# A change to a kernel

A Trainium2 kernel in raw Bass. Each change is traced through the code before it is run; then its result is given, and at the end why.

## The inputs

From the reference program:

~~~python
D_MODEL = 2048
BATCH = 1
SEQ = 256
DEPTH = 2
HEAD_DIM = 128
ROT_DIM = HEAD_DIM // 4
ROPE_THETA = 500000.0
NORM_EPS = 1e-6
DIL_GROUPS = ((128, 1), (512, 4), (2048, 16))
A_SLOTS = D_MODEL // 512
A_HEADS = A_SLOTS * len(DIL_GROUPS)
A_WIDTH = A_SLOTS * HEAD_DIM
B_Q_HEADS = D_MODEL // 256
B_KV_HEADS = B_Q_HEADS // 4
B_HALF_WINDOW = 128
B_WIDTH = B_Q_HEADS * HEAD_DIM
C_HEADS = D_MODEL // 256
C_DK = 128
C_DV = 128
C_WIDTH = C_HEADS * C_DV
C_CHUNK = 64
N_BRANCHES = 3
SPLIT_SIZES = (
    3 * A_HEADS * HEAD_DIM,
    A_WIDTH,
    B_Q_HEADS * HEAD_DIM,
    B_KV_HEADS * HEAD_DIM,
    B_KV_HEADS * HEAD_DIM,
    B_WIDTH,
    C_HEADS * C_DK,
    C_HEADS * C_DK,
    C_HEADS * C_DK,
    C_HEADS * C_DV,
    C_WIDTH,
    N_BRANCHES * D_MODEL,
)
IN_COLS = sum(SPLIT_SIZES)
kernel_name = "hybrid_dilated_window_hgrn2_encoder"
_drawn_inputs = setup_inputs
def setup_inputs(seed: int = 0) -> dict:
    key = jax.random.key(seed)
    ks = jax.random.split(key, 12)
    f32 = jnp.float32
    def dense(k, shape, fan_in):
        return jax.random.normal(k, shape, f32) * (fan_in ** -0.5)
    return {
        "x": jax.random.normal(ks[0], (BATCH, SEQ, D_MODEL), f32),
        "pre_norm": 1.0 + 0.05 * jax.random.normal(ks[1], (DEPTH, D_MODEL), f32),
        "post_norm": 1.0 + 0.05 * jax.random.normal(ks[2], (DEPTH, D_MODEL), f32),
        "w_in": dense(ks[3], (DEPTH, D_MODEL, IN_COLS), D_MODEL),
        "sink_logits": 0.5 * jax.random.normal(ks[4], (DEPTH, B_Q_HEADS), f32),
        "hgrn_lower_bounds": 0.5 * jax.random.normal(ks[5], (DEPTH, C_HEADS * C_DK), f32),
        "hgrn_norm": 1.0 + 0.05 * jax.random.normal(ks[6], (DEPTH, C_WIDTH), f32),
        "w_branch_a": dense(ks[7], (DEPTH, A_WIDTH, D_MODEL), A_WIDTH),
        "w_branch_b": dense(ks[8], (DEPTH, B_WIDTH, D_MODEL), B_WIDTH),
        "w_branch_c": dense(ks[9], (DEPTH, C_WIDTH, D_MODEL), C_WIDTH),
        "w_out": dense(ks[10], (DEPTH, D_MODEL, D_MODEL), D_MODEL),
    }
def setup_inputs(seed=0):
    import zlib
    import numpy as np
    out = dict(_drawn_inputs(seed))
    spreads = {}
    factors = {'sink_logits': 8.0}
    for name, (base, spread) in spreads.items():
        noise = np.random.default_rng([zlib.crc32(name.encode()), seed]).standard_normal(out[name].shape)
        drawn = base * np.exp(spread * noise) if base else spread * noise
        out[name] = __import__('jax').numpy.asarray(drawn.astype(out[name].dtype))
    for name, factor in factors.items():
        out[name] = (out[name] * factor).astype(out[name].dtype)
    return out
~~~

## The kernel

This version passes the check below. Parts that the changes do not touch are left out, as marked.

~~~python
from collections import namedtuple
from contextlib import ExitStack
import numpy as np
import concourse.bass as bass
from concourse import mybir
ALU = mybir.AluOpType
ACT = mybir.ActivationFunctionType
AX = mybir.AxisListType
F32 = mybir.dt.float32
F32R = mybir.dt.float32r
BF16 = mybir.dt.bfloat16
U8 = mybir.dt.uint8
P = 128
D = 2048
T = 256
MT = T // P
DEPTH = 2
KT = D // P
CW = 512
QK = 4
TILE = QK * CW
EPS = 1e-6
HD = 128
ROT = HD // 4
HALF = ROT // 2
THETA = 500000.0
SCALE = float(HD) ** -0.5
NEG = -1e30
GROUPS = ((128, 1), (512, 4), (2048, 16))
NG = len(GROUPS)
assert GROUPS[0][1] == 1 and all(dil % MT == 0 for _, dil in GROUPS[1:])
A_COLS = T + (NG - 1) * P
MASK_COLS = A_COLS + T
SLOTS = D // 512
BQ = D // 256
BKV = BQ // 4
BWIN = 128
CH = D // 256
LEVELS = 8
TINY = 1e-18
LN_TINY = float(-np.log(TINY))
CHUNKS = [("rope_qa", g, KT) for g in range(NG)] + [("rope_ka", g, KT) for g in range(NG)]
# ... lines 43 to 50 left out
STEP_OF = []
STEPS = []
# ... lines 53 to 55 left out
NSTEPS = len(STEPS)
OUT0 = len(CHUNKS) - 4
STEPS[STEP_OF[OUT0]:STEP_OF[OUT0 + 2]] = [(OUT0 + i, q) for i in range(2) for q in range(3)] + [(OUT0, 3), (OUT0 + 1, 3)]
ENDS = {_s: _c for _s, (_c, _q) in enumerate(STEPS) if _q == CHUNKS[_c][2] // QK - 1}
def end_of(kind, i):
    c = [n for n, x in enumerate(CHUNKS) if x[:2] == (kind, i)][0]
    return STEP_OF[c] + CHUNKS[c][2] // QK - 1
TURNED = [c for c, x in enumerate(CHUNKS) if x[0].startswith("rope") or x[0] in ("c_q", "c_zf", "c_zb")]
ROPED = [c for c in TURNED if CHUNKS[c][0].startswith("rope")]
MERGES = [c for c, x in enumerate(CHUNKS) if x[0].startswith("merge")]
A_UNITS = SLOTS * MT
B_UNITS = BKV * MT
UNITS = [end_of("v_a", NG - 1) + 2 + 2 * u for u in range(A_UNITS)]
UNITS += [end_of("rope_kv", 0) + 5 + 2 * u for u in range(B_UNITS)]
TURN_A = UNITS[A_UNITS - 1] + 9
TURN_B = [UNITS[-1] + 6, UNITS[-1] + 8]
REC = [TURN_B[1] + 2 + 15 * u for u in range(4)]
FIRST_LEVEL = 7
TILE_COLS = 32
BLOCK_AT = {2: (-3, -2, -1, 0), 6: (-3, -2, -1, 0), 7: (0,)}
KEEPS_AHEAD = {4: (1,), 5: (2,)}
KEEPS_BEHIND = {3: (-1, 0), 7: (3, 4), 8: (5, 6)}
Z_A_END = end_of("z_a", 3)
TURN_C = [REC[0] + 20, REC[1] + 19, REC[3] + 5, REC[3] + FIRST_LEVEL + 12]
SPLIT_C = [REC[3] + 1, REC[3] + 3, TURN_C[2] + 2, TURN_C[3] + 2]
assert SPLIT_C[0] > Z_A_END + 1
LANDING = 4
ROUNDED = 3
assert NSTEPS % LANDING == 0
SP_EXTRA = TURN_C[3] + 3 + LANDING
assert TURN_C[3] + 2 < end_of("z_c", 0) and SP_EXTRA + 6 < STEP_OF[CHUNKS.index(("out", 0, KT))]
APART_AT = 6
MASKS_AT = 7
PART_AT = [10, 12, 14, 16]
TOTAL = DEPTH * NSTEPS
assert STEP_OF[1] == LANDING and NSTEPS - STEP_OF[OUT0 + 3] == LANDING
X_TILES = [(0, 0), (1, 0), (0, 1), (1, 1), (2, 0), (2, 1), (3, 0), (3, 1)]
X_LAST = [(p, m) for m in range(MT) for p in range(4)]
WARM = 11
SILUS = [c for c, x in enumerate(CHUNKS) if x[0].startswith("gate") or x[0] == "c_q"]
SPLIT = 1280
PIECE = D // 4
PARAMS = KT + CH + BQ + DEPTH * CH + 1
def build(nc, W, X, X_TURNED, CONST, MASKS, LMASKS, PAR, POST, OUT):
    out_v = OUT.rearrange("b (m p) d -> p (b m) d", p=P)
    x_v = X.rearrange("b (m p) d -> p (b m) d", p=P)
    with ExitStack() as ctx:
        def sb(name, shape, dt=F32):
            return ctx.enter_context(nc.sbuf_tensor(name, shape, dt))
        def sem(name):
            return ctx.enter_context(nc.semaphore(name))
# ... lines 107 to 126 left out
        probsT = wide[:, 1028:2052]
        scores_a = [scores[:, b * A_COLS:(b + 1) * A_COLS] for b in range(2)]
        probsT_a = [probsT[:, b * A_COLS:(b + 1) * A_COLS] for b in range(2)]
        const = sb("const", [P, P + MT * ROT * 2])
        par = sb("par", [P, PARAMS])
        masks = sb("masks", [P, MT, MASK_COLS], BF16)
        lmasks = sb("lmasks", [P, LEVELS - 1, P], U8)
        lbs = sb("lbs", [P, 8, CH])
        small = sb("small", [P, 64])
        small2 = sb("small2", [P, 64])
        half_neg = sb("half_neg", [P, 1])
        warm = sb("warm", [P, P])
        extra = sb("extra", [P, 4, 512])
        def piece(at, shape, dt=F32):
            n = int(np.prod(shape))
            v = arena[:, at * K1 // 4: at * K1 // 4 + n]
            if len(shape) == 2:
                return v.rearrange("p (a b) -> p a b", b=shape[1])
            if len(shape) == 3:
                return v.rearrange("p (a b c) -> p a b c", b=shape[1], c=shape[2])
            return v
# ... lines 148 to 160 left out
        PI = piece(40, [2, 512])
        RX = piece(44, [2, 512])
        EQ = piece(48, [4, 512])
        S_diag = piece(56, [4, P])
# ... lines 165 to 204 left out
        acc = [ctx.enter_context(nc.psum_tensor(f"acc{i}", [P, MT * CW], F32)) for i in range(2)]
        side = [ctx.enter_context(nc.psum_tensor(f"side{i}", [P, MT * CW], F32)) for i in range(2)]
        accv = [a[:, :].rearrange("p (m c) -> p m c", m=MT) for a in acc]
        def acc_of(layer, c):
            return (layer + c) % 2
# ... lines 210 to 219 left out
        masks_landed = sem("masks_landed")
# ... lines 221 to 224 left out
        pe_step = sem("pe_step")
        dve_chain, pool_chain = sem("dve_chain"), sem("pool_chain")
        names = """acc_free0 acc_free1 x_landed
            x_squared x_rstd_ready apart_landed x_turned xT_hi_ready xT_ready
            staged roped turned tanhed scored masked probs probs_turned probs_copied attended
            normed branch_turned branch_hi branch_lo lb_ready rec_prep rec_exp logs_ready mixed grams
            decays scanned kept taken rec_out rec_squared rec_rstd_ready rec_y gated summed out_half out_squared out_summed
            out_rstd x_new parted_hi parted_lo""".split()
        PerLayer = namedtuple("PerLayer", names)
        of_layer = [PerLayer(*[sem(f"{n}_{layer}") for n in names]) for layer in range(DEPTH)]
        flat = lambda v: v.rearrange("p h t -> p (h t)")
        turns = [(TURN_A, gate_a, 4, aT_hi[:, :, :], aT_lo[:, :, :], None, flat(ab_turned))]
        for r in range(2):
# ... lines 238 to 248 left out
        TURN_AT = {t[0]: n for n, t in enumerate(turns)}
        def split_at(s):
            return SPLIT_C.index(s) + 3 if s in SPLIT_C else TURN_AT.get(s - 2) if s - 2 not in TURN_C else None
# ... lines 252 to 264 left out
        def halves(v, level):
            w = v.rearrange("p (n two l) -> p n two l", two=2, l=1 << level)
            return w[:, :, 0, :], w[:, :, 1, :]
        def apart(v):
            return v.rearrange("p (t m) -> p m t", m=MT)
        def unit(u):
            if u < A_UNITS:
                h, m = divmod(u, MT)
                q = [apart(qaT[:, g * SLOTS + h, :])[:, m] for g in range(NG)]
                k = [apart(kaT[:, g * SLOTS + h, :]) for g in range(NG)]
                return q, [k[0]] + [v[:, m] for v in k[1:]], m
            kv, m = divmod(u - A_UNITS, MT)
            q = [qbT[:, 4 * kv + i, m * P:(m + 1) * P] for i in range(4)]
            return q, [kbT[:, kv, :]] * 4, m
        def key_tiles(u):
            if u < A_UNITS:
                return [(t * P, 0, t) for t in range(MT)] + [(T + (g - 1) * P, g, u % MT) for g in range(1, NG)]
            return [(257 * i + t * P, i, t) for i in range(4) for t in range(MT)]
        LAST = len(UNITS) - 1
        def attended_at(u):
            return UNITS[u] + (5 if u < A_UNITS or u == LAST else 3)
        def rec_views(u):
            g, j = u // 2, 2 * (u % 2)
            flat = lambda v: v[:, j:j + 2, :].rearrange("p h t -> p (h t)")
            return flat(cq[g]), cz_both[g][:, :, j * T:(j + 2) * T], cv[g], gate_c[g], 4 * g + j, j
        def grams_at(s):
            last = [(u, s - 1 - REC[u] - FIRST_LEVEL) for u in range(4)]
            return [(u, l + i) for u, l in last if l in BLOCK_AT for i in BLOCK_AT[l]]
        def keys(l):
            return (EQ[:, 1], EQ[:, 2], wide[:, 512:1024], extra[:, 3], extra[:, 0])[(l + 1) % 5]
        def decayed_q(l):
            return (S_off_flat, EQ[:, 3], extra[:, 1], extra[:, 2])[l % 4]
        def gram_bank(l):
            n = (l + 1) % 4
            return side[n // 2][:, n % 2 * 512:n % 2 * 512 + 512]
        def met(l, part):
            of = part * TILE_COLS
            if l == LEVELS - 2:
                return of, (1 - of // 64) * 64, 64
            if l == LEVELS - 3:
                return of, (part ^ 1) * TILE_COLS, TILE_COLS
            return of, of, TILE_COLS
        def crossed(v, first, apart_by, level, step=1):
            w = v.rearrange("p a b -> p (a b)") if len(v.shape) == 3 else v
            n, length = 512 >> (level + 1), 1 << level
            at = w[:, first:first + 1]
            return bass.AP(at.tensor, at.offset, [at.ap[0], [apart_by, 2], [2 * length, n], [step, length]])
        def parted(dst, src, i):
            cols = slice(4 * i, 4 * i + 4)
            return (dst[:, cols, :].rearrange("p k (m t) -> p k m t", m=MT),
                    src[:, cols, :].rearrange("p k (t m) -> p k m t", m=MT).bitcast(F32))
        def tile_of(v, tile):
            p, m = tile
            return v[:, m, p * PIECE:(p + 1) * PIECE]
        def x_bank(n):
            return side[n % 4 // 2][:, n % 2 * 512:n % 2 * 512 + 512]
        def turn_x(pe, S, n):
            p, m = X_TILES[n]
            if n >= 4:
                pe.wait_ge(S.xT_ready, 4 * (n - 3))
            for i in range(4):
                k = 4 * p + i
                ins = pe.transpose(x_bank(n)[:, i * P:(i + 1) * P], x_sb[:, m, k * P:(k + 1) * P], ident)
            ins.then_inc(S.x_turned, 1)
        def split_x_hi(act, S, n):
            p, m = X_TILES[n]
            act.wait_ge(S.x_turned, n + 1)
            for i in range(4):
                k = 4 * p + i
                act.activation(xT_hi[:, k, m * P:(m + 1) * P], x_bank(n)[:, i * P:(i + 1) * P], ACT.Copy,
                               scale=pre_gain[:, k:k + 1]).then_inc(S.xT_hi_ready, 1)
        def split_x_lo(dve, S, n):
            p, m = X_TILES[n]
            cols = slice(m * P, (m + 1) * P)
            dve.wait_ge(S.xT_hi_ready, 4 * n + 4)
            for i in range(4):
                k = 4 * p + i
                dve.scalar_tensor_tensor(out=xT_lo[:, k, cols], in0=x_bank(n)[:, i * P:(i + 1) * P],
                                         scalar=pre_gain[:, k:k + 1], in1=xT_hi[:, k, cols].bitcast(F32),
                                         op0=ALU.mult, op1=ALU.subtract).then_inc(S.xT_ready, 1)
        def half_tile(g, n):
            return W[g][n * P // 2:(n + 1) * P // 2].rearrange("a (b c) -> (a b) c", b=2)
        def first_gain(p, i):
            return x_turned_in[:, p, QK * T + i:QK * T + i + 1]
        def split_first_hi(act, p):
            act.wait_ge(x_turned_landed[p], 16)
            for i in range(QK):
                act.activation(xT_hi[:, QK * p + i, :], x_turned_in[:, p, i * T:(i + 1) * T], ACT.Copy,
                               scale=first_gain(p, i)).then_inc(of_layer[0].xT_hi_ready, 1)
        def split_first_lo(dve, p):
            for i in range(QK):
                k = QK * p + i
                dve.wait_ge(of_layer[0].xT_hi_ready, k + 1)
                dve.scalar_tensor_tensor(out=xT_lo[:, k, :], in0=x_turned_in[:, p, i * T:(i + 1) * T],
                                         scalar=first_gain(p, i), in1=xT_hi[:, k, :].bitcast(F32), op0=ALU.mult,
                                         op1=ALU.subtract).then_inc(of_layer[0].xT_ready, 1)
        def times_landed(g):
            return g // LANDING + (g % LANDING >= 2)
        def w_hi_of(act, g):
            return act.activation(w_hi[:, g % ROUNDED, :], raw[:, g % LANDING, :], ACT.Copy)
        def w_lo_of(eng, g, cols):
            return eng.tensor_tensor(w_lo[:, g % LANDING, cols], raw[:, g % LANDING, cols], w_hi[:, g % ROUNDED, cols].bitcast(F32),
                                     ALU.subtract)
        DVE_COLS, POOL_COLS = slice(0, SPLIT), slice(SPLIT, TILE)
        def evacuated(eng, S, c):
            if c in TURNED:
                eng.wait_ge(S.staged, TURNED.index(c) + 1)
            else:
                eng.wait_ge((S.acc_free0, S.acc_free1)[c % 2], len([x for x in range(c % 2, c + 1, 2) if x not in TURNED]))
        with nc.Block() as block:
            @block.sync
            def _(sp):
                def weights(g):
                    sp.dma_start(raw[:, g % LANDING, :], W[g]).then_inc(w_landed[g % LANDING], 16)
                def x_turned_of(p):
                    sp.dma_start(x_turned_in[:, p, :], X_TURNED[p]).then_inc(x_turned_landed[p], 16)
                def x_of(m):
                    sp.dma_start(x_sb[:, m, :], x_v[:, m, :]).then_inc(x_in[m], 16)
                def store(layer, order, n):
                    sp.wait_ge(of_layer[layer].x_new, n + 1)
                    sp.dma_start(tile_of(out_v, order[n]), tile_of(x_sb, order[n])).then_inc(x_stored, 16)
                x_turned_of(0)
                sp.dma_start(raw[:, 0, 2 * CW:], half_tile(0, 1)).then_inc(w0_landed[1], 16)
                x_turned_of(1)
                for n in range(2):
                    cols = slice(2 * n * CW, 2 * (n + 1) * CW)
                    sp.dma_start(raw[:, 1, cols], half_tile(1, n)).then_inc(w1_landed[n], 16)
                x_turned_of(2)
                weights(2)
                x_turned_of(3)
                sp.dma_start(par[:, :], PAR[0]).then_inc(par_landed, 16)
                sp.dma_start(const[:, :], CONST).then_inc(const_landed, 16)
                weights(3)
                x_of(0)
                for layer in range(DEPTH):
                    S = of_layer[layer]
                    for s in range(NSTEPS):
                        g = layer * NSTEPS + s + LANDING
                        if g < TOTAL:
                            sp.wait_ge(pe_step, g - LANDING + 1)
                            weights(g)
                        if layer == 0 and s == 0:
                            x_of(1)
                        if layer == 0 and s == 1:
                            sp.dma_start(y[:, 0, 0:MT * MASK_COLS], MASKS).then_inc(masks_landed, 16)
                        if layer == 0 and s == 2:
                            sp.dma_start(y[:, 1, 0:(LEVELS - 1) * P], LMASKS).then_inc(masks_landed, 16)
                        if s == APART_AT:
                            sp.wait_ge(S.x_rstd_ready, 1)
                            for i in range(MT):
                                part = slice(i * P // MT, (i + 1) * P // MT)
                                for m in range(MT):
                                    sp.dma_start(apart_pair[part, m], rstd_pair[m:P:MT, i]).then_inc(S.apart_landed, 16)
                        if layer and s == 0:
                            for n in range(6, 8):
                                store(layer - 1, X_TILES, n)
                        p = s + LANDING - SP_EXTRA
                        if 0 <= p < 4:
                            if p == 0:
                                sp.wait_ge(S.branch_lo, 7)
                                if layer:
                                    sp.wait_ge(x_stored, 128 * layer)
                            cols = slice(p * PIECE, (p + 1) * PIECE)
                            sp.dma_start(x_sb[:, :, cols], (out_v if layer else x_v)[:, :, cols]).then_inc(S.x_landed, 16)
                        if p == 4:
                            sp.dma_start(post_gain, POST[layer].partition_broadcast(P)).then_inc(S.x_landed, 16)
                            if layer + 1 < DEPTH:
                                sp.dma_start(par[:, :], PAR[layer + 1]).then_inc(par_landed, 16)
                    if layer + 1 < DEPTH:
                        for n in range(6):
# ... lines 435 to 439 left out
            def _(pool):
                count = [0]
                def link(ins):
                    count[0] += 1
                    ins.then_inc(pool_chain, 1)
                    pool.wait_ge(pool_chain, count[0])
                def lo(g):
                    pool.wait_ge(hi_ready, g)
                    w_lo_of(pool, g, POOL_COLS).then_inc(lo_pool, 1)
                def power(dst, src, mean):
                    n = src.shape[1]
                    link(pool.tensor_scalar(dst, src, mean, EPS, ALU.mult, ALU.add))
                    return pool.tensor_tensor(dst, dst, half_neg[:, :].broadcast_to([P, n]), ALU.pow)
                pool.memset(half_neg[:, :], -0.5)
                pool.memset(out_sq[:, :, 4:5], EPS).then_inc(eps_ready, 1)
                for layer in range(DEPTH):
                    S = of_layer[layer]
# ... lines 457 to 499 left out
            def _(act):
                def hi(g):
                    act.wait_ge(w_landed[g % LANDING], 16 * times_landed(g))
                    if g >= ROUNDED:
                        act.wait_ge(pe_step, g - ROUNDED + 1)
                    w_hi_of(act, g).then_inc(hi_ready, 1)
                def out_square(layer, i, m):
                    c = OUT0 + i
                    of_it = of_layer[layer]
                    act.activation(stage[:, m, :], accv[acc_of(layer, c)][:, m, :], ACT.Square, scale=D ** -0.5,
                                   accum_out=out_sq[:, m, i:i + 1]).then_inc(of_it.out_squared, 1)
                def x_square(S, m):
                    act.activation(wide[:, 0:D], x_sb[:, m, :], ACT.Square,
                                   accum_out=x_sumsq[:, m:m + 1]).then_inc(S.x_squared, 1)
                def scaled(dst, src, func, scale, done=None):
                    for m in range(MT):
                        ins = act.activation(dst[:, m], src[:, m], func, scale=scale[:, m:m + 1])
                    if done is not None:
                        ins.then_inc(done, 1)
# ... lines 519 to 521 left out
                for layer in range(DEPTH):
                    S = of_layer[layer]
# ... lines 524 to 562 left out
                    for s in range(3, NSTEPS):
# ... lines 564 to 661 left out
                        for u in range(4):
                            d = s - REC[u]
                            head = rec_views(u)[4]
                            if d == 1:
# ... lines 666 to 671 left out
                                act.wait_ge(S.rec_exp, 5 * u + 1)
                                act.activation(EQ[:, 0:2], EQ[:, 0:2], ACT.Exp, scale=-1.0).then_inc(S.rec_exp, 1)
                                act.wait_ge(S.rec_exp, 5 * u + 2)
                                act.activation(EQ[:, 2:4], EQ[:, 0:2], ACT.Ln, bias=1.0).then_inc(S.rec_exp, 1)
                            if d == 3:
                                act.wait_ge(S.rec_prep, 2 * u + 1)
                                act.activation(EQ[:, 2:4], PI, ACT.Exp)
                                act.activation(EQ[:, 0:2], RX, ACT.Exp, scale=-1.0).then_inc(S.rec_exp, 1)
                            if d == 5:
                                act.wait_ge(S.rec_prep, 2 * u + 2)
# ... lines 682 to 687 left out
                            if 0 <= l < LEVELS:
                                if l == 0:
                                    act.wait_ge(S.logs_ready, u + 1)
                                else:
                                    if l >= 4:
                                        act.wait_ge(S.grams, (LEVELS + 1) * u + l - 3)
                                    act.wait_ge(S.scanned, (LEVELS - 1) * u + l)
                                n, L = 512 >> (l + 1), 1 << l
                                act.activation(crossed(keys(l), 0, L, l), crossed(RX, 0, 512 + L, l), ACT.Exp, scale=-1.0)
                                act.wait_ge(S.mixed, (LEVELS + 1) * u + l + 1)
                                act.activation(crossed(EQ[:, 0], 0, L, l), crossed(PI, 0, 512 + L, l),
                                               ACT.Exp).then_inc(S.decays, 1)
                            if d == FIRST_LEVEL + 8:
                                act.wait_ge(S.grams, (LEVELS + 1) * (u + 1))
                                act.activation(S_off_flat, gram_bank(LEVELS - 1), ACT.Copy).then_inc(S.taken, 1)
                            if d == FIRST_LEVEL + 10:
                                act.wait_ge(S.rec_out, u + 1)
                                for i in range(4):
                                    ins = act.activation(wide[:, i * P:(i + 1) * P], side[1][:, i * P:(i + 1) * P], ACT.Square,
                                                         scale=0.5, accum_out=rec_sq[:, i:i + 1])
                                ins.then_inc(S.rec_squared, 1)
                    act.wait_ge(S.out_half, 1)
                    act.wait_ge(S.out_squared, 6)
                    out_square(layer, 3, 0)
                    if layer + 1 < DEPTH:
                        hi((layer + 1) * NSTEPS + 1)
                    else:
                        act.wait_ge(pe_step, TOTAL)
                        act.wait_ge(S.out_squared, 7)
                        out_square(layer, 3, 1)
            @block.vector
            def _(dve):
                count = [0]
                def link(ins):
                    count[0] += 1
                    ins.then_inc(dve_chain, 1)
                    dve.wait_ge(dve_chain, count[0])
                def lo(g):
                    dve.wait_ge(hi_ready, g)
                    w_lo_of(dve, g, DVE_COLS).then_inc(lo_dve, 1)
                def out_scaled(layer, i, m):
                    c = OUT0 + i
                    return dve.tensor_tensor(y[:, m, i * CW:(i + 1) * CW], accv[acc_of(layer, c)][:, m],
                                             post_gain[:, i * CW:(i + 1) * CW], ALU.mult)
                def out_chunk(layer, i):
                    S = of_layer[layer]
                    dve.wait_ge(S.branch_turned, 8 + i)
                    for m in range(MT):
                        dve.wait_ge(S.out_squared, 2 * i + m + 1)
                        ins = out_scaled(layer, i, m)
                    ins.then_inc((S.acc_free0, S.acc_free1)[(OUT0 + i) % 2], 1)
                def out_sum(S, m):
                    dve.wait_ge(S.out_squared, 7 + m)
                    dve.tensor_reduce(sumsq[:, m:m + 1], out_sq[:, m, :], AX.X, ALU.add).then_inc(S.out_summed, 1)
                def renew(layer, tile):
                    S, (p, m) = of_layer[layer], tile
                    dve.wait_ge(S.out_rstd, m + 1)
                    if p < 3 or m == 1 or layer + 1 < DEPTH:
                        evacuated(dve, S, OUT0 + p)
                    dve.scalar_tensor_tensor(out=tile_of(x_sb, tile), in0=tile_of(y, tile), scalar=rstd[:, m:m + 1],
                                             in1=tile_of(x_sb, tile), op0=ALU.mult, op1=ALU.add).then_inc(S.x_new, 1)
# ... lines 749 to 762 left out
                def rope(c, n):
                    dve.wait_ge(S.staged, TURNED.index(c) + 1)
                    st = stage[:, :, 0:n * HD].rearrange("p m (h d) -> p m h d", d=HD)
                    ta = ropes[:, 0, 0:MT * n * ROT].rearrange("p (m h r) -> p m h r", m=MT, h=n)
                    tb = ropes[:, 1, 0:MT * n * ROT].rearrange("p (m h r) -> p m h r", m=MT, h=n)
                    wide_ = lambda v, w: v[:, :, None, :].broadcast_to([P, MT, n, w])
                    dve.tensor_tensor(ta, st[:, :, :, 0:ROT], wide_(cosT, ROT), ALU.mult)
                    dve.tensor_tensor(tb[:, :, :, 0:HALF], st[:, :, :, HALF:ROT], wide_(sinT[:, :, 0:HALF], HALF), ALU.mult)
                    link(dve.tensor_tensor(tb[:, :, :, HALF:ROT], st[:, :, :, 0:HALF], wide_(sinT[:, :, HALF:ROT], HALF),
                                           ALU.mult))
                    dve.tensor_tensor(st[:, :, :, 0:ROT], ta, tb, ALU.add).then_inc(S.roped, 1)
                def turn_blocks(dst, src, blocks):
                    for b in blocks:
                        ch, pos = slice(b // 4 * 32, b // 4 * 32 + 32), slice(b % 4 * 32, b % 4 * 32 + 32)
                        ins = dve.transpose(dst[ch].rearrange("p h (m t) -> p m h t", m=MT)[:, :, :, pos],
                                            src[pos].rearrange("p m (h d) -> p m h d", d=HD)[:, :, :, ch])
                    return ins
                def turn_probs(b, blocks):
                    by_tile = lambda v: v.rearrange("p (n k) -> p n k", k=P)
                    for block in blocks:
                        keys_, queries = slice(block // 4 * 32, block // 4 * 32 + 32), slice(block % 4 * 32, block % 4 * 32 + 32)
                        ins = dve.transpose(by_tile(probsT_a[b][keys_])[:, :, queries],
                                            by_tile(scores_a[b][queries])[:, :, keys_])
                    return ins
                def turn_last_probs(blocks):
                    by_head = lambda v: v.rearrange("p (i k) -> p i k", i=4)[:, :, 0:T].rearrange("p i (t k) -> p i t k", k=P)
                    by_tile = lambda v: v.rearrange("p (i t q) -> p i t q", i=4, q=P)
                    for block in blocks:
                        keys_, queries = slice(block // 4 * 32, block // 4 * 32 + 32), slice(block % 4 * 32, block % 4 * 32 + 32)
                        ins = dve.transpose(by_tile(probsT[keys_])[:, :, :, queries], by_head(scores[queries])[:, :, :, keys_])
                    return ins
                def keep(u, l):
                    dve.wait_ge(S.grams, (LEVELS + 1) * u + l + 2)
                    src = gram_bank(l).rearrange("p (b t) -> p b t", t=P)
                    if l < 0:
                        ins = dve.tensor_copy(S_diag, src)
                    else:
                        dve.wait_ge(S.kept, LEVELS * u + l + 1)
                        ins = dve.copy_predicated(S_diag, lmasks[:, l:l + 1, :].broadcast_to([P, 4, P]), src)
                    ins.then_inc(S.kept, 1)
                def turn_chunk(c, blocks):
                    kind, i, _ = CHUNKS[c]
                    n = 2 if kind == "rope_kv" else 4
                    if kind in ("c_q", "c_zf", "c_zb"):
                        dve.wait_ge(S.branch_turned, 1)
                        dst = {"c_q": cq[i], "c_zf": cz[i][0], "c_zb": cz[i][1]}[kind]
                    else:
                        dst = {"rope_qa": qaT, "rope_ka": kaT, "rope_qb": qbT, "rope_kv": kbT}[kind][:, n * i:n * i + n]
                    ins = turn_blocks(dst, stage[:, :, 0:n * HD], blocks)
                    if 15 in blocks:
                        ins.then_inc(S.turned, 1)
                dve.memset(warm[:, :], 0.0).then_inc(warm_ready, 1)
                for layer in range(DEPTH):
                    S = of_layer[layer]
# ... lines 817 to 835 left out
                    else:
                        B = of_layer[layer - 1]
# ... lines 838 to 857 left out
                    for s in range(3, NSTEPS):
# ... lines 859 to 861 left out
                            lower_bounds()
                        if layer == 0 and s == MASKS_AT:
                            dve.wait_ge(masks_landed, 32)
                            dve.tensor_copy(masks[:, :, :].rearrange("p m c -> p (m c)"),
                                            y[:, 0, 0:MT * MASK_COLS])
                        if layer == 0 and s == MASKS_AT + 1:
                            dve.tensor_copy(lmasks[:, :, :].rearrange("p l c -> p (l c)"), y[:, 1, 0:(LEVELS - 1) * P])
                        if s in PART_AT:
                            dst, src = parted(xP_lo, xT_lo, PART_AT.index(s))
                            dve.tensor_copy(dst, src).then_inc(S.parted_lo, 1)
                        for u in range(4):
                            d = s - REC[u]
                            q, z, _, gate, head, j = rec_views(u)
                            nine = (LEVELS + 1) * u
                            if d == 2:
# ... lines 877 to 881 left out
                                link(ins)
                                dve.tensor_scalar(z, PI, LN_TINY, 0.0, ALU.add, ALU.min).then_inc(S.rec_prep, 1)
                            if d == 4:
                                dve.wait_ge(S.rec_exp, 5 * u + 4)
                                dve.tensor_scalar(EQ[:, 2:4], EQ[:, 2:4], TINY, None, ALU.max).then_inc(S.rec_prep, 1)
                                for h in range(2):
                                    cols = slice(h * T, (h + 1) * T)
                                    dve.tensor_scalar(q[:, cols], q[:, cols], one_lb[:, head + h:head + h + 1], None, ALU.mult)
                                dve.tensor_tensor(keys(-1), EQ[:, 0], EQ[:, 1], ALU.add).then_inc(S.mixed, 1)
                            if d == 6:
                                dve.wait_ge(S.rec_exp, 5 * u + 5)
                                for h in range(2):
                                    cols = slice(h * T, (h + 1) * T)
                                    ins = dve.scalar_tensor_tensor(out=PI[:, :, cols], in0=z[:, :, cols],
                                                                   scalar=lb_tiny[:, head + h:head + h + 1],
                                                                   in1=EQ[:, 2:4, cols], op0=ALU.mult, op1=ALU.add)
                                ins.then_inc(S.logs_ready, 1)
                            l = d - FIRST_LEVEL
                            for n in KEEPS_AHEAD.get(l, ()):
                                keep(u, n)
                            if 0 <= l < LEVELS:
                                if l == 0 and u:
                                    dve.wait_ge(S.rec_out, u)
                                if l >= 4:
                                    dve.wait_ge(S.grams, nine + l - 2)
                                dve.wait_ge(S.decays, LEVELS * u + l + 1)
                                dve.tensor_tensor(decayed_q(l), q, EQ[:, 0], ALU.mult).then_inc(S.mixed, 1)
                            for n in KEEPS_BEHIND.get(l, ()):
                                keep(u, n)
                            if d == FIRST_LEVEL + 11:
                                dve.wait_ge(S.rec_rstd_ready, u + 1)
                                evacuated(dve, S, CHUNKS.index(("gate_c", u // 2, KT)))
                                for h in range(2):
                                    for m in range(MT):
                                        i = h * MT + m
                                        part = gate[:, m, (j + h) * HD:(j + h + 1) * HD]
                                        ins = dve.scalar_tensor_tensor(out=part, in0=side[1][:, i * P:(i + 1) * P],
                                                                       scalar=rec_rstd[:, i:i + 1], in1=part,
                                                                       op0=ALU.mult, op1=ALU.mult)
                                ins.then_inc(S.rec_y, 1)
                        for u, s0 in enumerate(UNITS):
                            b = u % 2
# ... lines 924 to 1077 left out
            def _(pe):
                def mm(out, a, b, start=True, stop=True):
                    return pe.matmul(out, a, b, start=start, stop=stop)
# ... lines 1081 to 1127 left out
                def renewed(layer, n):
                    pe.wait_ge(of_layer[layer - 1].x_new, n + 1)
                    turn_x(pe, of_layer[layer], n)
# ... lines 1131 to 1151 left out
                def last_two_steps():
# ... lines 1153 to 1156 left out
                    hi_pass(b, by_tile, [0])
                    lo_pass(b, [0]).then_inc(S.out_half, 1)
                    hi_pass(a, by_tile[4:], [1])
                    lo_pass(a, [1]).then_inc(pe_step, 1)
# ... lines 1161 to 1165 left out
                        renewed(layer + 1, 1)
                def level_grams(s):
                    for u, l in grams_at(s):
                        q = rec_views(u)[0]
                        n = (LEVELS + 1) * u + l + 1
                        pe.wait_ge(S.mixed, n + 1)
                        if l >= 3:
                            pe.wait_ge(S.kept, LEVELS * u + l - 2)
                        elif u:
                            pe.wait_ge(S.kept, LEVELS * u)
                            pe.wait_ge(S.taken, u)
                        if n == 0:
                            pe.wait_ge(S.branch_lo, 3)
                        if l == 1 and u:
                            pe.wait_ge(S.rec_y, u)
                        dst = gram_bank(l)
                        qq = q if l < 0 else decayed_q(l)
                        for b in range(4):
                            at = b * P
                            if l == LEVELS - 1:
                                h, st = divmod(b, 2)
                                to = h * T + (1 - st) * P
                                ins = mm(dst[:, at:at + P], keys(l)[:, at:at + P], qq[:, to:to + P])
                                continue
                            for part in range(P // TILE_COLS):
                                of, to, n_to = met(l, part)
                                ins = mm(dst[of:of + TILE_COLS, at + to:at + to + n_to],
                                         keys(l)[:, at + of:at + of + TILE_COLS], qq[:, at + to:at + to + n_to])
                        ins.then_inc(S.grams, 1)
                def rec_outs(s):
                    for u in range(4):
                        _, _, v, _, _, j = rec_views(u)
                        if s == REC[u] + FIRST_LEVEL + 9:
                            pe.wait_ge(S.kept, LEVELS * (u + 1))
                            pe.wait_ge(S.taken, u + 1)
                            evacuated(pe, S, CHUNKS.index(("c_v", u // 2, KT)))
                            if u:
                                pe.wait_ge(S.rec_y, u)
                            for h in range(2):
                                for tt in range(MT):
                                    i = h * MT + tt
                                    o = side[1][:, i * P:(i + 1) * P]
                                    mm(o, S_diag[:, i], v[:, tt, (j + h) * HD:(j + h + 1) * HD], stop=False)
                                    ins = mm(o, S_off[:, h * MT + 1 - tt], v[:, 1 - tt, (j + h) * HD:(j + h + 1) * HD],
                                             start=False)
                            ins.then_inc(S.rec_out, 1)
                pe.wait_ge(warm_ready, 1)
                for _ in range(WARM):
                    mm(side[1][:, 512:512 + P], warm[:, :], warm[:, :])
                for layer in range(DEPTH):
                    S = of_layer[layer]
# ... lines 1217 to 1267 left out
def constants():
# ... lines 1269 to 1280 left out
    mask_rows = []
    for m in range(MT):
        rows = slice(m * P, (m + 1) * P)
        a = [v[apart][:, apart][rows] for v in masks[:NG]]
        mask_rows.append(np.concatenate([a[0]] + [v[:, rows] for v in a[1:]] + [masks[NG][rows]], 1))
    masks = np.concatenate(mask_rows, 1)
    p = np.arange(P)
    levels = [((p[:, None] >> (l + 1)) == (p[None, :] >> (l + 1))) & ((p[:, None] >> l) != (p[None, :] >> l))
              for l in range(LEVELS - 1)]
    lmasks = np.stack(levels, 1).astype(np.float32).reshape(P, -1)
    return const, np.ascontiguousarray(masks), np.ascontiguousarray(lmasks)
def tiles(w):
    k, n = w.shape
    return w.reshape(k // (P * QK), QK, P, n // CW, CW).transpose(3, 0, 2, 1, 4)
W_IN_ORDER = [0, 1, 2, 3, 4, 5, 6, 7, 8, 9, 13, 14, 10, 11, 12, 15, 17, 19, 21, 23, 16, 18, 20, 22, 24]
def stream_of(w_in, w_a, w_b, w_c, w_out):
    t = tiles(w_in)
    parts = [t[c] for c in W_IN_ORDER]
    for b, w in enumerate((w_a, w_b, w_c)):
        z = tiles(w)
        for j in range(4):
            parts += [t[25 + 4 * b + j], z[j]]
    out = tiles(w_out)
    parts += [out[0, :3], out[1, :3], out[0, 3:], out[1, 3:], out[2], out[3]]
    return np.concatenate(parts, 0).reshape(NSTEPS, P, TILE)
def kernel(x, pre_norm, post_norm, w_in, sink_logits, hgrn_lower_bounds, hgrn_norm, w_branch_a, w_branch_b,
# ... lines 1307 to 1310 left out
        np.asarray(a) for a in (x, pre_norm, post_norm, w_in, sink_logits, hgrn_lower_bounds, hgrn_norm, w_branch_a,
                                w_branch_b, w_branch_c, w_out))
    const, masks, lmasks = constants()
# ... lines 1314 to 1326 left out
    aps = [nc.dram_tensor(n, a.shape, mybir.dt.from_np(a.dtype), kind="ExternalInput").ap() for n, a in arrays.items()]
    out = nc.dram_tensor("x_out", x.shape, F32, kind="ExternalOutput").ap()
# ... lines 1329 to 1332 left out
~~~

## The check

Each version is built for the chip and then run in the instruction-level simulator with its race detector on. The run must end, and the outputs must be finite and agree with the reference within bounds. A version can fail by a data race, a semaphore race, a deadlock, NaN or inf, wrong values, a read of memory that it has not written, or a refusal by the build. The simulator fills memory that was never written with NaN and refuses most reads of bytes that still belong to an earlier tile.

## Change 1, to the kernel above

~~~diff
--- before.py
+++ after.py
@@ -72,9 +72,10 @@
 REC = [TURN_B[1] + 2 + 15 * u for u in range(4)]
 FIRST_LEVEL = 7
 TILE_COLS = 32
+NARROW = 5
 BLOCK_AT = {2: (-3, -2, -1, 0), 6: (-3, -2, -1, 0), 7: (0,)}
-KEEPS_AHEAD = {4: (1,), 5: (2,)}
-KEEPS_BEHIND = {3: (-1, 0), 7: (3, 4), 8: (5, 6)}
+KEEPS_BEHIND = {3: (-1, 0, 1, 2), 7: (3, 4)}
+KEEPS = 7
 Z_A_END = end_of("z_a", 3)
 TURN_C = [REC[0] + 20, REC[1] + 19, REC[3] + 5, REC[3] + FIRST_LEVEL + 12]
 SPLIT_C = [REC[3] + 1, REC[3] + 3, TURN_C[2] + 2, TURN_C[3] + 2]
@@ -130,7 +131,8 @@
         const = sb("const", [P, P + MT * ROT * 2])
         par = sb("par", [P, PARAMS])
         masks = sb("masks", [P, MT, MASK_COLS], BF16)
-        lmasks = sb("lmasks", [P, LEVELS - 1, P], U8)
+        lmasks = sb("lmasks", [P, NARROW, TILE_COLS], U8)
+        S_narrow = sb("S_narrow", [P, 4, TILE_COLS])
         lbs = sb("lbs", [P, 8, CH])
         small = sb("small", [P, 64])
         small2 = sb("small2", [P, 64])
@@ -228,7 +230,7 @@
             x_squared x_rstd_ready apart_landed x_turned xT_hi_ready xT_ready
             staged roped turned tanhed scored masked probs probs_turned probs_copied attended
             normed branch_turned branch_hi branch_lo lb_ready rec_prep rec_exp logs_ready mixed grams
-            decays scanned kept taken rec_out rec_squared rec_rstd_ready rec_y gated summed out_half out_squared out_summed
+            decays scanned kept spread taken rec_out rec_squared rec_rstd_ready rec_y gated summed out_half out_squared out_summed
             out_rstd x_new parted_hi parted_lo""".split()
         PerLayer = namedtuple("PerLayer", names)
         of_layer = [PerLayer(*[sem(f"{n}_{layer}") for n in names]) for layer in range(DEPTH)]
@@ -295,8 +297,12 @@
         def decayed_q(l):
             return (S_off_flat, EQ[:, 3], extra[:, 1], extra[:, 2])[l % 4]
         def gram_bank(l):
-            n = (l + 1) % 4
-            return side[n // 2][:, n % 2 * 512:n % 2 * 512 + 512]
+            if l == LEVELS - 1:
+                return side[0][:, 0:512]
+            if l == LEVELS - 2:
+                return side[1][:, 0:256]
+            return side[0][:, (l + 1) * P:(l + 2) * P]
+        decays = side[1][:, 512:1024]
         def met(l, part):
             of = part * TILE_COLS
             if l == LEVELS - 2:
@@ -408,7 +414,7 @@
                         if layer == 0 and s == 1:
                             sp.dma_start(y[:, 0, 0:MT * MASK_COLS], MASKS).then_inc(masks_landed, 16)
                         if layer == 0 and s == 2:
-                            sp.dma_start(y[:, 1, 0:(LEVELS - 1) * P], LMASKS).then_inc(masks_landed, 16)
+                            sp.dma_start(y[:, 1, 0:NARROW * TILE_COLS], LMASKS).then_inc(masks_landed, 16)
                         if s == APART_AT:
                             sp.wait_ge(S.x_rstd_ready, 1)
                             for i in range(MT):
@@ -695,9 +701,22 @@
                                 n, L = 512 >> (l + 1), 1 << l
                                 act.activation(crossed(keys(l), 0, L, l), crossed(RX, 0, 512 + L, l), ACT.Exp, scale=-1.0)
                                 act.wait_ge(S.mixed, (LEVELS + 1) * u + l + 1)
-                                act.activation(crossed(EQ[:, 0], 0, L, l), crossed(PI, 0, 512 + L, l),
+                                act.activation(crossed(decays, 0, L, l), crossed(PI, 0, 512 + L, l),
                                                ACT.Exp).then_inc(S.decays, 1)
                             if d == FIRST_LEVEL + 8:
+                                if u:
+                                    act.wait_ge(S.rec_out, u)
+                                act.wait_ge(S.grams, (LEVELS + 1) * u + LEVELS)
+                                act.wait_ge(S.kept, KEEPS * u + NARROW + 1)
+                                for part in range(4):
+                                    of, to, n = met(LEVELS - 3, part)
+                                    src = gram_bank(LEVELS - 3)[of:of + TILE_COLS].rearrange("p (b t) -> p b t", t=n)
+                                    act.activation(S_diag[of:of + TILE_COLS, :, to:to + n], src, ACT.Copy)
+                                for half in range(2):
+                                    of, to, n = met(LEVELS - 2, 2 * half)
+                                    src = gram_bank(LEVELS - 2)[of:of + n].rearrange("p (b t) -> p b t", t=n)
+                                    ins = act.activation(S_diag[of:of + n, :, to:to + n], src, ACT.Copy)
+                                ins.then_inc(S.spread, 1)
                                 act.wait_ge(S.grams, (LEVELS + 1) * (u + 1))
                                 act.activation(S_off_flat, gram_bank(LEVELS - 1), ACT.Copy).then_inc(S.taken, 1)
                             if d == FIRST_LEVEL + 10:
@@ -792,14 +811,20 @@
                         ins = dve.transpose(by_tile(probsT[keys_])[:, :, :, queries], by_head(scores[queries])[:, :, :, keys_])
                     return ins
                 def keep(u, l):
-                    dve.wait_ge(S.grams, (LEVELS + 1) * u + l + 2)
-                    src = gram_bank(l).rearrange("p (b t) -> p b t", t=P)
-                    if l < 0:
-                        ins = dve.tensor_copy(S_diag, src)
+                    dve.wait_ge(S.grams, (LEVELS + 1) * u + (4 if l <= 2 else 7))
+                    src = gram_bank(l).rearrange("p (b t) -> p b t", t=TILE_COLS)
+                    n = KEEPS * u + l + 1
+                    if l >= 0:
+                        dve.wait_ge(S.kept, n)
+                        dve.copy_predicated(S_narrow[:, :, :], lmasks[:, l:l + 1, :].broadcast_to([P, 4, TILE_COLS]), src).then_inc(S.kept, 1)
                     else:
-                        dve.wait_ge(S.kept, LEVELS * u + l + 1)
-                        ins = dve.copy_predicated(S_diag, lmasks[:, l:l + 1, :].broadcast_to([P, 4, P]), src)
-                    ins.then_inc(S.kept, 1)
+                        dve.tensor_copy(S_narrow[:, :, :], src).then_inc(S.kept, 1)
+                    if l == NARROW - 1:
+                        dve.wait_ge(S.kept, n + 1)
+                        for part in range(4):
+                            of = slice(part * TILE_COLS, (part + 1) * TILE_COLS)
+                            ins = dve.tensor_copy(S_diag[of, :, of], S_narrow[of, :, :])
+                        ins.then_inc(S.kept, 1)
                 def turn_chunk(c, blocks):
                     kind, i, _ = CHUNKS[c]
                     n = 2 if kind == "rope_kv" else 4
@@ -865,7 +890,7 @@
                             dve.tensor_copy(masks[:, :, :].rearrange("p m c -> p (m c)"),
                                             y[:, 0, 0:MT * MASK_COLS])
                         if layer == 0 and s == MASKS_AT + 1:
-                            dve.tensor_copy(lmasks[:, :, :].rearrange("p l c -> p (l c)"), y[:, 1, 0:(LEVELS - 1) * P])
+                            dve.tensor_copy(lmasks[:, :, :].rearrange("p l c -> p (l c)"), y[:, 1, 0:NARROW * TILE_COLS])
                         if s in PART_AT:
                             dst, src = parted(xP_lo, xT_lo, PART_AT.index(s))
                             dve.tensor_copy(dst, src).then_inc(S.parted_lo, 1)
@@ -897,15 +922,13 @@
                                                                    in1=EQ[:, 2:4, cols], op0=ALU.mult, op1=ALU.add)
                                 ins.then_inc(S.logs_ready, 1)
                             l = d - FIRST_LEVEL
-                            for n in KEEPS_AHEAD.get(l, ()):
-                                keep(u, n)
                             if 0 <= l < LEVELS:
                                 if l == 0 and u:
                                     dve.wait_ge(S.rec_out, u)
                                 if l >= 4:
                                     dve.wait_ge(S.grams, nine + l - 2)
                                 dve.wait_ge(S.decays, LEVELS * u + l + 1)
-                                dve.tensor_tensor(decayed_q(l), q, EQ[:, 0], ALU.mult).then_inc(S.mixed, 1)
+                                dve.tensor_tensor(decayed_q(l), q, decays, ALU.mult).then_inc(S.mixed, 1)
                             for n in KEEPS_BEHIND.get(l, ()):
                                 keep(u, n)
                             if d == FIRST_LEVEL + 11:
@@ -1169,14 +1192,16 @@
                         q = rec_views(u)[0]
                         n = (LEVELS + 1) * u + l + 1
                         pe.wait_ge(S.mixed, n + 1)
-                        if l >= 3:
-                            pe.wait_ge(S.kept, LEVELS * u + l - 2)
+                        if l == LEVELS - 1:
+                            pe.wait_ge(S.kept, KEEPS * u + 4)
+                        elif u and l <= 2:
+                            pe.wait_ge(S.kept, KEEPS * u)
+                            pe.wait_ge(S.taken, u)
                         elif u:
-                            pe.wait_ge(S.kept, LEVELS * u)
-                            pe.wait_ge(S.taken, u)
+                            pe.wait_ge(S.spread, u)
                         if n == 0:
                             pe.wait_ge(S.branch_lo, 3)
-                        if l == 1 and u:
+                        if l == LEVELS - 2 and u:
                             pe.wait_ge(S.rec_y, u)
                         dst = gram_bank(l)
                         qq = q if l < 0 else decayed_q(l)
@@ -1189,14 +1214,15 @@
                                 continue
                             for part in range(P // TILE_COLS):
                                 of, to, n_to = met(l, part)
-                                ins = mm(dst[of:of + TILE_COLS, at + to:at + to + n_to],
+                                ins = mm(dst[of:of + TILE_COLS, b * n_to:(b + 1) * n_to],
                                          keys(l)[:, at + of:at + of + TILE_COLS], qq[:, at + to:at + to + n_to])
                         ins.then_inc(S.grams, 1)
                 def rec_outs(s):
                     for u in range(4):
                         _, _, v, _, _, j = rec_views(u)
                         if s == REC[u] + FIRST_LEVEL + 9:
-                            pe.wait_ge(S.kept, LEVELS * (u + 1))
+                            pe.wait_ge(S.kept, KEEPS * (u + 1))
+                            pe.wait_ge(S.spread, u + 1)
                             pe.wait_ge(S.taken, u + 1)
                             evacuated(pe, S, CHUNKS.index(("c_v", u // 2, KT)))
                             if u:
@@ -1284,9 +1310,8 @@
         a = [v[apart][:, apart][rows] for v in masks[:NG]]
         mask_rows.append(np.concatenate([a[0]] + [v[:, rows] for v in a[1:]] + [masks[NG][rows]], 1))
     masks = np.concatenate(mask_rows, 1)
-    p = np.arange(P)
-    levels = [((p[:, None] >> (l + 1)) == (p[None, :] >> (l + 1))) & ((p[:, None] >> l) != (p[None, :] >> l))
-              for l in range(LEVELS - 1)]
+    p, c = np.arange(P)[:, None] % TILE_COLS, np.arange(TILE_COLS)[None, :]
+    levels = [((p >> (l + 1)) == (c >> (l + 1))) & ((p >> l) != (c >> l)) for l in range(NARROW)]
     lmasks = np.stack(levels, 1).astype(np.float32).reshape(P, -1)
     return const, np.ascontiguousarray(masks), np.ascontiguousarray(lmasks)
 def tiles(w):
~~~

### Trace

1. Hunks in order.
 - Constants: `NARROW = 5`, `KEEPS = 7`; `KEEPS_AHEAD` goes; `KEEPS_BEHIND = {3: (-1, 0, 1, 2), 7: (3, 4)}`.
 - SBUF: `lmasks` becomes [P,5,32] U8; `S_narrow` [P,4,32] is new.
 - Semaphore `spread`, one per layer.
 - `gram_bank` repacked; `decays` = `side[1][:, 512:1024]`.
 - Mask DMA is 160 columns wide.
 - ACT: the query decay goes to `decays` in PSUM; at d = 15, six copies into `S_diag`, then `spread`.
 - DVE: `keep` rewritten; mask copy of 160 columns; `decayed_q` reads `decays`.
 - PE: waits on `kept`/`spread`/`taken`/`rec_y` changed; destination columns `b * n_to`; `rec_outs` also waits for `spread`.
 - Host: 32-wide masks for five levels.

2. Bank map. Each side tensor is 1024 fp32, two banks. Levels -1,0,1,2 take `side[0]` columns 0:128, 128:256, 256:384, 384:512 (bank A). Levels 3,4,5 take 512:640, 640:768, 768:896 (bank B). Level 6 takes `side[1]` 0:256 (bank C). Level 7 takes all of bank A. `decays` is bank D. Widths: `met` gives n_to = 32 up to level 5, so 4 × 32 = 128 columns; at level 6, 64, so 256. No matmul crosses a bank. Each is a closed group with start and stop, so a later start in the same bank clears bits without losing data.

3. Does `S_diag` get every cell? DVE writes the 32x32 diagonal blocks `S_diag[of, :, of]`. For level 5 `met(5, part)` gives to = 32, 0, 96, 64 for of = 0, 32, 64, 96. For level 6, `met(6, 0)` = (0, 64, 64) and `met(6, 2)` = (64, 0, 64); PE parts 0 and 1 share to = 64, parts 2 and 3 share to = 0, matching a copy of 64 partitions. Diagonal, neighbour and far blocks add up to 128x128. The source rearranges give [32,4,32] and [64,4,64], equal to the destinations.

4. Masks. `p` is (128,1) modulo 32 and `c` is (1,32); each level is (128,32), the stack (128,5,32), reshaped to (128,160), matching `NARROW * TILE_COLS`. Inside a 32-block any p != c differs first at one of bits 0..4, so the five masks replace every off-diagonal cell that `tensor_copy` of level -1 put down. Lines that declare the DRAM array are partly left out in `kernel`; the printed line takes `a.shape`. The mask stays U8 and `S_narrow` is written whole by level -1 before a predicated copy.

5. `kept` counts. Unit u: level -1 raises it to 7u+1, level 0 waits 7u+1 and raises to 7u+2, and so on; level 4 waits n = 7u+5, raises to 7u+6, waits n+1 = 7u+6, and the last block copy gives 7u+7 = KEEPS*(u+1). u = 0: 7; u = 3: 28. Only DVE increments it, so no other increment can meet a wait.

6. `keep` against PE. For levels up to 2 the wait is grams 9u+4, all four grams of bank A. For levels 3 and 4 it is 9u+7, counting -1..5, the whole of bank B. PE may then be writing level 6, in bank C. Level 7 rewrites bank A after `kept` 7u+4, which is keeps -1,0,1,2 done. No PE write meets a DVE read in a bank here.

7. ACT spread at d = 15. It waits grams 9u+8 (level 6 written) and `kept` 7u+6, after which DVE has finished reading bank B. DVE's four `S_diag` copies may still run, but they read SBUF and write diagonal blocks; ACT writes only other blocks, so the bytes are disjoint. PE's level 7 goes to bank A, while ACT reads B and C; ACT reads A only after grams 9(u+1).

8. Reuse by the next unit. Levels -1..2 of u wait `kept` 7u and `taken` u: bank A was read by DVE and by ACT's `S_off_flat` copy. Levels 3..6 wait `spread` u: banks B and C as read by ACT; DVE's reads of B are under 7u. Level 6 also waits `rec_y` u, since bank C held the outputs. Level 7 takes only 7u+4, but PE passed `taken` earlier in its order. `S_narrow` of the next unit is written after grams 9(u+1)+4, whose matmuls waited `kept` 7(u+1), so its old readers are done.

9. `S_diag` against `rec_outs`: PE waits kept 7(u+1), spread u+1 and taken u+1 before reading. The next unit's DVE writes come after its l = 0 wait for `rec_out`; ACT has its own `rec_out` wait. `rec_outs` overwrites bank C after ACT's level 6 read, covered by `spread`.

10. `decays` handshake. `mixed` is 9u+1 after level -1 and 9u+l+2 after level l. ACT waits 9u+l+1, so the previous level's DVE read of bank D has ended; at l = 0 of u = 1 it waits 10, past level 7's 9. DVE waits `decays` 8u+l+1. `crossed` covers 2·n·L = 512 elements: l = 0 has 2 × 256 × 1, l = 3 has 2 × 32 × 8, l = 7 has 2 × 2 × 128. It takes its tensor and offset from the view, so it stays in bank D. ACT writes fp32; DVE takes `q` from SBUF and one input from PSUM, within the one-PSUM-input limit the Trainium skill's PSUM page gives.

11. Does another user of bank D collide? Decays are now written from d = 7, while grams begin at d = 10. For u = 0, PE waits `branch_lo` 3 before its first grams; the last split is at TURN_B[1]+2 = REC[0]. ACT's l = 0 write waits `logs_ready`, which DVE raises at d = 6, later in its FIFO. Whether DVE does the low part is in left-out lines, but GpSimd cannot reach PSUM. `TURN_C[2]` = REC[3]+5 with its split at REC[3]+7 meets u = 3's first decay; where the C turns land is left out (lines 238 to 248) and nothing printed places them in bank D.

12. Progress. d = 10: PE levels -1..2, mixed ready from d = 9; DVE keeps at d = 10. d = 14: PE levels 3..6; DVE's l = 7 waits grams 9u+5, level 3, which needs no later DVE work. Then keeps 3 and 4; ACT at d = 15; PE level 7 at d = 15 and outputs at d = 16. Level 3 of u > 0 waits `spread` u, raised a unit earlier. No cycle.

13. Removed waits: the level >= 3 wait on `kept` protected rotating banks that no longer rotate. `EQ[:, 0]` is no longer overwritten by ACT per level; `keys(-1)` reads it at d = 4, before. SBUF falls by 736 bytes for `lmasks` and rises by 512.

14. Weighing. No fault follows from the printed lines. The riskiest new access is ACT's write of `decays` into bank D, closed by the `mixed` wait inside a unit and by `logs_ready` at its start; the placement of the C turns remains unseen. A pass is the forecast, a race on a side bank the next likeliest result.

Verdict before the run: it passes the check (chance of passing: 77 in 100).

### Result

The version passed the check. It also gave the right result on a Trainium2 chip.

## Why change 1 passed

A near version failed with a data race:

~~~text
PsumBankConflict: PSUM bank conflict (core 0): DVE READ(side0) and the earlier PE WRITE(side0) both use PSUM bank 4, partitions 0-31, and nothing orders them: the earlier instruction is PE instruction #2352 and engine DVE is only synchronized with PE instructions through #2331.
Prior Instruction I-10453 :  PE Matmult out=[dt.float32@side0_set+288:[[1024, 32], [1, 32]]] in=[dt.float32@arena_49_set+13952:[[19456, 128], [1, 32]], dt.float32@wide_set+640:[[2052, 128], [1, 32]]] start_tensor_calc=True stop_tensor_calc=True tile_size=(128, 32) tile_position=(0, 0) 
[cut]
~~~

From that version to this one:

~~~diff
--- before.py
+++ after.py
@@ -708,4 +708,5 @@
                                     act.wait_ge(S.rec_out, u)
                                 act.wait_ge(S.grams, (LEVELS + 1) * u + LEVELS)
+                                act.wait_ge(S.kept, KEEPS * u + NARROW + 1)
                                 for part in range(4):
                                     of, to, n = met(LEVELS - 3, part)
@@ -811,5 +812,5 @@
                     return ins
                 def keep(u, l):
-                    dve.wait_ge(S.grams, (LEVELS + 1) * u + l + 2)
+                    dve.wait_ge(S.grams, (LEVELS + 1) * u + (4 if l <= 2 else 7))
                     src = gram_bank(l).rearrange("p (b t) -> p b t", t=TILE_COLS)
                     n = KEEPS * u + l + 1
~~~

The weak place is four gram levels sharing one bank. `gram_bank` now puts levels -1 to 2 in `side[0]` columns 0:512, PE writes these levels back to back, and DVE's `keep` reads them from that same bank. The deciding rule is on the Trainium skill's PSUM page: two engines must not touch the same bank and 32-partition quadrant at once, even at different columns.

`dve.wait_ge(S.grams, (LEVELS + 1) * u + (4 if l <= 2 else 7))` keeps it. A keep in the first bank starts after all four of its grams, one in the second after levels 3, 4 and 5. Level 7 returns to the first bank only after `KEEPS * u + 4`.

The near version waited `l + 2`, one gram for level -1. Its message shows a PE write at `side0_set+288` with `wide_set+640` as operand: level 1, `b` = 1, `part` = 0. At 16 matmuls per level, #2352 is the fifth of level 1 and #2331 the last of level -1. DVE was therefore synchronized through level -1 only, so the reader is likely `keep(u, -1)`.

The added `act.wait_ge(S.kept, KEEPS * u + NARROW + 1)` keeps ACT's level 5 copy apart from DVE's reads of levels 3 and 4 in the second bank. The page counts reads against reads as collisions. A version lacking only that wait was not run.

The trace in hindsight. The forecast was right. Step 6 decided it: grams 9u+4 and 9u+7 are waited for before a keep, which is what the near version lacked. Step 7 closed the ACT and DVE pair with `kept` 7u+6. Step 11 rested on left-out lines for where the C turns land, and step 14 took `logs_ready` as the start guard of bank D without printed proof that earlier PE writes there are ordered. The simulator's pass with its race detector settles that doubt for the checker, and the reported correct chip run agrees. Step 14 named `decays` as the riskiest access, while the near run broke at the shared gram bank.

To carry over. When results that had a PSUM bank each are packed into one bank, check that every reader is ordered against every write to that bank and 32-partition quadrant (the reader waits for the write, or the write waits for the reader), not only against its own columns, and that readers on two engines are ordered as well.
